# Single-layer trunk: gated linear recurrence, spatial gating, squared-ReLU MLP, final RMSNorm

A Trainium2 kernel in Tile, and a series of changes to it. Each change is traced through the code, then its result is given.

Weights stream through `item()`, which walks one list of items: it loads raw blocks some items ahead (`load_down` loads those of the down projection), splits each into an F32R high and low part, and hands them to TensorE, where three matmuls stand for one fp32 product. The first part runs the input projections, the spatial mixing, the recurrent scan, both branches and the output projection; squares, gates and norms run on ScalarE, VectorE and GpSimd, with `later` and `tick` spacing dependent work. The MLP works in four chunks of 1,024 hidden units, and each chunk's down projection uses seven block products `p1` to `p7`, whose weight sums rewrite the `dn_raw` tiles in place and whose factor sums go to `fs` tiles (`p5`, `p6`) or rewrite the `fa` tiles in place (`p3`, `p7`). After each product its PSUM bank, which may still hold earlier products, is added into a quarter of the `xk` tiles, and `last` squares the finished quarters, forms `r3` and writes the rows out. Dependencies follow the order in which the code emits accesses, so a rewrite emitted too early is honoured as written.

## The inputs

The reference program's inputs, by name, type and shape:

~~~text
x: float32 [1, 512, 1024]
norm_mix_g: float32 [1, 1024]
w_in: float32 [1, 1024, 6656]
conv_w: float32 [1, 4, 1280]
conv_b: float32 [1, 1280]
lru_w_a: float32 [1, 20, 64, 64]
lru_b_a: float32 [1, 20, 64]
lru_w_x: float32 [1, 20, 64, 64]
lru_b_x: float32 [1, 20, 64]
lru_lambda: float32 [1, 1280]
sgu_ln_g: float32 [1, 1024]
sgu_ln_b: float32 [1, 1024]
sgu_w_s: float32 [1, 8, 128, 128]
sgu_b_s: float32 [1, 8, 128]
w_branch_a: float32 [1, 1280, 1024]
w_branch_b: float32 [1, 1024, 1024]
w_out: float32 [1, 1024, 1024]
norm_ffn_g: float32 [1, 1024]
w_up: float32 [1, 1024, 4096]
w_down: float32 [1, 4096, 1024]
final_norm_g: float32 [1024]
~~~

## The kernel

This version passes the check below.

~~~python
from contextlib import ExitStack
import numpy as np
import concourse.bass as bass
import concourse.tile as tile
from concourse import mybir
from concourse.masks import make_identity
from concourse._compat import with_exitstack
F32 = mybir.dt.float32
F32R = mybir.dt.float32r
AF = mybir.ActivationFunctionType
ALU = mybir.AluOpType
P = 128
T = 512
D = 1024
KT = D // P
R = 1280
RT = R // P
NB = T // P
G = 8
FF = 4096
NCH = 4
FT = FF // NCH // P
EPS = 1e-6
UB = 8
WARM = 10
ORDER = (
    "gb0 x0 gb1 g0 gb2 x1 gb3 g1 gb4 x2 bb0 g2 bb1 x3 gb5 g3 bb2 x4 gb6 g4 bb3 x5 gb7 g5 bb4 x6 ga0 g6 "
    "bb5 x7 ga1 g7 bb6 x8 ga2 g8 bb7 x9 ga3 g9 ga4 ga5 ga6 ga7 ba0 ba1 ba2 ba3 ba4 ba5 ba6 ba7"
)
ORDER = [(s[:-1], int(s[-1])) for s in ORDER.split()]
C_GMIX = 0
C_GFFN = C_GMIX + KT
C_CW = C_GFFN + KT
C_CB = C_CW + 4 * RT
C_BA = C_CB + RT
C_BX = C_BA + RT
C_LAM = C_BX + RT
C_BS = C_LAM + RT
NPAR = C_BS + G
PRODUCTS = ("p1", "p2", "p5", "p6", "p3", "p7", "p4")
HK = KT // 2
HT = T // 2
AHEAD = 120
def mlp_steps():
    steps = [("up", 0, j) for j in range(FT)]
    for c in range(NCH):
        more = [("up", c + 1, j) for j in range(FT)] if c + 1 < NCH else []
        order = PRODUCTS if c + 1 < NCH else ("p2", "p1") + PRODUCTS[2:]
        for q in order:
            if c + 2 == NCH and q == "p4":
                steps += more
                more = []
            steps.append(("dn", c, q))
            n = 2 if c + 2 == NCH and q == "p3" else 1
            steps += more[:n]
            more = more[n:]
        steps += more
    return steps
@with_exitstack
def trunk(ctx: ExitStack, tc: tile.TileContext, xT, wall, wdn, lruw, wsT, par, ln, out):
    nc = tc.nc
    n_units = wall.shape[0]
    const = ctx.enter_context(tc.tile_pool(name="const", bufs=1))
    wp = ctx.enter_context(tc.tile_pool(name="wp", bufs=3))
    ps_stack = ExitStack()
    ps = ps_stack.enter_context(tc.tile_pool(name="ps", bufs=8, space=bass.MemoryType.PSUM, reuse_waits="tile"))
    padp = ctx.enter_context(tc.tile_pool(name="padp", bufs=1, side="right"))
    pad = padp.tile([P, 8], F32, name="pad")
    nc.vector.memset(pad, 0.0)
    x_stack, t_stack = ExitStack(), ExitStack()
    xp = x_stack.enter_context(tc.tile_pool(name="xp", bufs=24, side="right", reuse_waits="tile"))
    tp = t_stack.enter_context(tc.tile_pool(name="tp", bufs=52, reuse_waits="tile"))
    def t2(name, dt=F32, shape=None):
        return tp.tile(shape or [P, T], dt, tag="t2", name=name)
    def tx(name, dt=F32):
        return xp.tile([P, T], dt, tag="tx", name=name)
    def psum(name):
        return ps.tile([P, T], F32, tag="ps", name=name)
    par_sb = const.tile([P, NPAR], F32, name="par_sb")
    def pc(i):
        return par_sb[:, i : i + 1]
    ones = const.tile([P, P], F32, name="ones")
    nc.vector.memset(ones, 1.0 / D)
    warm = psum("warm")
    for _ in range(WARM):
        nc.tensor.matmul(warm[:, 0:P], ones, ones, start=True, stop=True)
    eps_t = const.tile([P, 1], F32, name="eps_t")
    nc.vector.memset(eps_t, EPS)
    first_table = const.tile([P, 1], F32, name="first_table")
    nc.scalar.activation(first_table, eps_t, AF.Sqrt)
    def split(src, hi, lo, scale=None):
        if scale is None:
            nc.scalar.activation(hi, src, AF.Copy)
            nc.vector.tensor_tensor(out=lo, in0=src, in1=hi.bitcast(F32), op=ALU.subtract)
        else:
            nc.scalar.activation(hi, src, AF.Copy, scale=scale)
            nc.vector.scalar_tensor_tensor(
                out=lo, in0=src, scalar=scale, in1=hi.bitcast(F32), op0=ALU.mult, op1=ALU.subtract
            )
    def parts(name, src, scale=None, shape=None, new=None):
        if new is None:
            hi, lo = t2(f"{name}h", F32R, shape), t2(f"{name}l", F32R, shape)
        else:
            hi, lo = new(f"{name}h", F32R), new(f"{name}l", F32R)
        split(src, hi, lo, scale)
        return hi, lo
    now = [0]
    due = {}
    mp = [None]
    def later(n, fn):
        due.setdefault(now[0] + n, []).append(fn)
    def tick():
        now[0] += 1
        for fn in due.pop(now[0], []):
            fn()
    n_first = n_units - NCH * FT
    items = [("u", u) for u in range(n_first)]
    steps = mlp_steps()
    for s in steps:
        if s[0] == "up":
            items.append(("u", n_first + s[1] * FT + s[2]))
        else:
            items += [("d", s[1], s[2], h) for h in range(2)]
    raws, ready, summed = {}, {}, set()
    dn_raw = {}
    pos = [0]
    def load_item(n, pieces=1):
        if n >= len(items) or items[n][0] != "u" or n in raws:
            return
        u = items[n][1]
        raws[n] = wp.tile([P, UB * P], F32, tag="wraw", name=f"wraw{u}")
        w = UB * P // pieces
        for i in range(pieces):
            nc.sync.dma_start(out=raws[n][:, i * w : (i + 1) * w], in_=wall[u][:, i * w : (i + 1) * w])
    def load_down(c, j):
        if c >= NCH:
            return
        q, h = ("b11", "b21", "b12", "b22")[j // 2], j % 2
        t = dn_raw[c, q, h] = mp[0].tile([P, 2 * T], F32, tag="raw", name=f"raw{c}{q}{h}", bufs=8)
        nc.sync.dma_start(out=t, in_=wdn[c, j])
    def sum_item(n):
        if n >= len(items) or items[n][0] != "d" or n in summed:
            return
        summed.add(n)
        _, c, q, h = items[n]
        terms = {
            "p5": ("b12", "b12", "b11"), "p6": ("b12", "b22", "b12"), "p7": ("b11", "b12", "b11"), "p4": ("b21", "b21", "b12")
        }.get(q)
        if terms:
            out_, in0, in1 = (dn_raw[c, x, h] for x in terms)
            nc.vector.tensor_tensor(out=out_, in0=in0, in1=in1, op=ALU.subtract)
    def by_dma(n):
        kind = items[n][0]
        return n >= n_first and (kind == "u" or (items[n][1] == NCH - 1 and items[n][2] in ("p2", "p6", "p3", "p4")))
    def split_item(n, pieces=1):
        if n >= len(items) or n in ready:
            return
        hi = wp.tile([P, UB * P], F32R, tag="whi", name=f"whi{n}", bufs=4)
        lo = wp.tile([P, UB * P], F32R, tag="wlo", name=f"wlo{n}", bufs=4)
        if items[n][0] == "u":
            src = raws.pop(n)
        else:
            _, c, q, h = items[n]
            sum_item(n)
            src = dn_raw[c, {"p1": "b11", "p2": "b21", "p5": "b12", "p6": "b12", "p3": "b22", "p7": "b11", "p4": "b21"}[q], h]
        if by_dma(n):
            nc.scalar.activation(hi, src, AF.Copy)
            nc.scalar.activation(lo, hi.bitcast(F32), AF.Copy, scale=-1.0)
            nc.gpsimd.dma_start(out=lo, in_=src, accum_op=ALU.add)
        else:
            w = UB * P // pieces
            for i in range(pieces):
                sl = slice(i * w, (i + 1) * w)
                split(src[:, sl], hi[:, sl], lo[:, sl])
        ready[n] = (hi, lo)
    prep = [None]
    def ahead_of(n, whole):
        if prep[0] is not None:
            prep[0](n, whole)
    def item():
        n = pos[0]
        pos[0] += 1
        ready.pop(n - 1, None)
        ahead = 3 if n < n_first - 1 else 4
        for i in range(6):
            ahead_of(n + i, i < 3)
            if i < ahead:
                split_item(n + i)
            else:
                sum_item(n + i)
        for i in range(ahead, 6):
            load_item(n + i)
        return ready[n]
    block = [UB, None]
    def blocks(n=1):
        if block[0] == UB:
            block[:] = [0, item()]
        sl = slice(block[0] * P, (block[0] + n) * P)
        block[0] += n
        return block[1][0][:, sl], block[1][1][:, sl]
    def mm3(acc, lhs, rhs, start, stop):
        nc.tensor.matmul(acc, lhs[0], rhs[0], start=start, stop=False)
        nc.tensor.matmul(acc, lhs[0], rhs[1], start=False, stop=False)
        nc.tensor.matmul(acc, lhs[1], rhs[0], start=False, stop=stop)
    def col_tile(name, mov):
        acc = psum(name)
        n = len(mov)
        for k in range(n):
            mm3(acc, blocks(), mov[k], k == 0, k == n - 1)
        return acc
    xts = [t2(f"xt{k}") for k in range(KT)]
    def load_x(k):
        nc.sync.dma_start(out=xts[k], in_=xT[k])
    nc.sync.dma_start(out=par_sb, in_=par)
    load_x(0)
    load_item(0, 2)
    load_x(1)
    load_x(2)
    load_item(1)
    load_x(3)
    load_x(4)
    load_item(2)
    for k in range(5, KT):
        load_x(k)
    xg = [None] * KT
    ssq = t2("ssq")
    def x_in(k):
        xg[k] = parts(f"xg{k}", xts[k], pc(C_GMIX + k), new=tx)
    def x_sq(k):
        if k == 0:
            nc.gpsimd.tensor_tensor(out=ssq, in0=xts[k], in1=xts[k], op=ALU.mult)
        else:
            sq = t2(f"sq{k}")
            nc.scalar.activation(sq, xts[k], AF.Square)
            nc.gpsimd.tensor_tensor(out=ssq, in0=ssq, in1=sq, op=ALU.add)
    with tc.manual_schedule():
        x_in(0)
        split_item(0, 2)
    r_tok = const.tile([P, NB], F32, name="r_tok")
    r_b = const.tile([P, T], F32, name="r_b")
    def rms_in():
        ms_t = psum("ms_t")
        for b in range(NB):
            nc.tensor.matmul(
                ms_t[:, 2 * b : 2 * b + 2], ssq[:, b * P : (b + 1) * P], ones[:, 0:2], start=True, stop=True
            )
        ms_b = psum("ms_b")
        nc.tensor.matmul(ms_b, ones, ssq, start=True, stop=True)
        nc.scalar.activation(
            r_tok, ms_t[:, 0 : 2 * NB].rearrange("p (b c) -> p b c", c=2)[:, :, 0], AF.Sqrt, bias=eps_t
        )
        nc.scalar.activation(r_b, ms_b, AF.Sqrt, bias=eps_t)
        nc.vector.reciprocal(r_tok, r_tok)
        nc.vector.reciprocal(r_b, r_b)
    def tok_half(name, h, mid=None):
        acc = [psum(f"{name}{h}_{b}") for b in range(NB)]
        for k in range(KT):
            if mid is not None:
                mid(k)
            w = blocks(4)
            for i, (wi, xi) in enumerate(((0, 0), (1, 0), (0, 1))):
                for b in range(NB):
                    nc.tensor.matmul(
                        acc[b], xg[k][xi][:, b * P : (b + 1) * P], w[wi],
                        start=k == 0 and i == 0, stop=k == KT - 1 and i == 2,
                    )
            if k % 2:
                tick()
        return acc
    def first(k):
        if k + 1 < KT:
            x_in(k + 1)
        if k < 6:
            x_sq(k)
        if k == 4:
            x_sq(6)
            x_sq(7)
        if k == KT - 1:
            rms_in()
    v_t = [[t2(f"v{b}_{h}") for h in range(2)] for b in range(NB)]
    u_t = [[tx(f"u{b}_{h}") for h in range(2)] for b in range(NB)]
    stats = const.tile([P, NB, 2, 6], F32, name="stats")
    mv = const.tile([P, NB, 2], F32, name="mv")
    rstd = const.tile([P, NB], F32, name="rstd")
    def v_out(h, acc):
        for b in range(NB):
            nc.scalar.activation(v_t[b][h], acc[b], AF.Gelu_apprx_tanh, scale=r_tok[:, b : b + 1])
            nc.vector.bn_stats(out=stats[:, b, h, :], in_=v_t[b][h])
    def v_stats():
        for b in range(NB):
            nc.vector.bn_aggr(out=mv[:, b, :], in_=stats[:, b, :, :].rearrange("p a c -> p (a c)"))
        nc.scalar.activation(rstd, mv[:, :, 1], AF.Sqrt, bias=eps_t)
        nc.vector.reciprocal(rstd, rstd)
    def u_out(h, acc):
        for b in range(NB):
            nc.scalar.activation(u_t[b][h], acc[b], AF.Gelu_apprx_tanh, scale=r_tok[:, b : b + 1])
    ln_sb = [[None, None], [None, None]]
    ws = []
    lw = []
    ident = const.tile([P, P], F32, name="ident")
    def side_loads():
        for i in range(2):
            for h in range(2):
                t = ln_sb[i][h] = t2(f"ln{i}_{h}")
                nc.scalar.dma_start(out=t, in_=ln[i : i + 1, h * T : (h + 1) * T].partition_broadcast(P))
        make_identity(nc, ident)
    def ws_in(i):
        raw = t2(f"wsr{i}")
        nc.scalar.dma_start(out=raw, in_=wsT[:, i * T : (i + 1) * T])
        nc.gpsimd.memset(raw.rearrange("p (g t) -> p g t", t=P)[64:128, :, 0:64], 0.0)
        later(1, lambda: ws.append(parts(f"ws{i}", raw)))
    def lw_in(i):
        raw = t2(f"lwr{i}")
        nc.scalar.dma_start(out=raw, in_=lruw[:, i * T : (i + 1) * T])
        later(1, lambda: lw.append(parts(f"lw{i}", raw)))
    def lru_block(j, n):
        s = (j % 2) * 2 + n
        return tuple(a[:, s * P : (s + 1) * P] for a in lw[j // 2])
    sp = const.tile([P, RT], F32, name="sp")
    ea = const.tile([P, RT], F32, name="ea")
    q = const.tile([P, RT], F32, name="q")
    q2 = const.tile([P, RT], F32, name="q2")
    cneg = const.tile([P, RT], F32, name="cneg")
    cpos = const.tile([P, RT], F32, name="cpos")
    def decay():
        lam = wp.tile([P, RT], F32, tag="wraw", name="lam")
        nc.sync.dma_start(out=lam, in_=par[:, C_LAM : C_LAM + RT])
        nc.scalar.activation(ea, lam, AF.Abs)
        nc.scalar.activation(ea, ea, AF.Exp, scale=-1.0)
        nc.vector.tensor_scalar(out=q, in0=ea, scalar1=2.0, scalar2=None, op0=ALU.add)
        nc.vector.reciprocal(q, q)
        nc.vector.tensor_tensor(out=q, in0=q, in1=ea, op=ALU.mult)
        nc.vector.tensor_tensor(out=q2, in0=q, in1=q, op=ALU.mult)
        nc.vector.memset(sp, 1.0 / 17.0)
        for n in range(15, 0, -2):
            nc.vector.tensor_tensor(out=sp, in0=sp, in1=q2, op=ALU.mult)
            nc.vector.tensor_scalar(out=sp, in0=sp, scalar1=1.0 / n, scalar2=None, op0=ALU.add)
        nc.vector.tensor_tensor(out=sp, in0=sp, in1=q, op=ALU.mult)
        nc.vector.tensor_scalar(out=q, in0=lam, scalar1=-1.0, scalar2=0.0, op0=ALU.mult, op1=ALU.max)
        nc.vector.scalar_tensor_tensor(out=sp, in0=sp, scalar=2.0, in1=q, op0=ALU.mult, op1=ALU.add)
        nc.vector.tensor_scalar(out=cneg, in0=sp, scalar1=-8.0, scalar2=None, op0=ALU.mult)
        nc.vector.tensor_scalar(out=cpos, in0=sp, scalar1=8.0, scalar2=None, op0=ALU.mult)
    vn = {}
    def norm_v(g):
        h, c0 = divmod(g * P, T)
        t = t2(f"vn{g}", F32, [P, NB, P])
        for b in range(NB):
            nc.vector.tensor_scalar(
                out=t[:, b, :], in0=v_t[b][h][:, c0 : c0 + P], scalar1=mv[:, b, 0:1], scalar2=rstd[:, b : b + 1],
                op0=ALU.subtract, op1=ALU.mult,
            )
        gl, bl = (ln_sb[i][h][:, c0 : c0 + P].unsqueeze(1).broadcast_to([P, NB, P]) for i in range(2))
        nc.vector.tensor_tensor(out=t, in0=t, in1=gl, op=ALU.mult)
        nc.vector.tensor_tensor(out=t, in0=t, in1=bl, op=ALU.add)
        vn[g] = parts(f"vn{g}", t, None, [P, NB, P])
    yb = [None] * G
    def mix(g):
        h, c0 = divmod(g * P, T)
        wg = tuple(a[:, (g % 4) * P : (g % 4 + 1) * P] for a in ws[g // 4])
        acc = psum(f"mix{g}")
        mm3(acc, wg, vn.pop(g), True, True)
        ybt = t2(f"ybt{g}", F32, [P, NB, P])
        for b in range(NB):
            nc.vector.scalar_tensor_tensor(
                out=ybt[:, b, :], in0=acc[:, b * P : (b + 1) * P], scalar=pc(C_BS + g),
                in1=u_t[b][h][:, c0 : c0 + P], op0=ALU.add, op1=ALU.mult,
            )
        def turn():
            tr = psum(f"ybT{g}")
            for b in range(NB):
                nc.tensor.transpose(tr[:, b * P : (b + 1) * P], ybt[:, b, :], ident)
            yb[g] = parts(f"yb{g}", tr)
        later(2, turn)
    acc = tok_half("v", 0, first)
    v_out(0, acc)
    later(1, side_loads)
    later(2, decay)
    later(3, lambda: ws_in(0))
    acc = tok_half("v", 1)
    v_out(1, acc)
    v_stats()
    for g in range(G):
        later(1 + g - g // 4, lambda g=g: norm_v(g))
    later(1, lambda: ws_in(1))
    later(5, lambda: lw_in(0))
    acc = tok_half("u", 0)
    u_out(0, acc)
    acc = tok_half("u", 1)
    u_out(1, acc)
    for g in range(G):
        later(1 + g, lambda g=g: mix(g))
    h_t, ya = [None] * RT, [None] * RT
    def x_out(j, acc):
        xrp = tp.tile([P, T + 4], F32, tag="xrp", name=f"xrp{j}", bufs=2)
        nc.gpsimd.memset(xrp[:, 0:4], 0.0)
        nc.vector.tensor_tensor(out=xrp[:, 4:], in0=acc, in1=r_b, op=ALU.mult)
        xr = t2(f"xr{j}")
        nc.vector.tensor_scalar(
            out=xr, in0=xrp[:, 1 : 1 + T], scalar1=pc(C_CW + j), scalar2=pc(C_CB + j), op0=ALU.mult, op1=ALU.add
        )
        for k in range(1, 4):
            nc.vector.scalar_tensor_tensor(
                out=xr, in0=xrp[:, 1 + k : 1 + k + T], scalar=pc(C_CW + k * RT + j), in1=xr, op0=ALU.mult, op1=ALU.add
            )
        ya_, yb_ = t2(f"xra{j}", F32R), t2(f"xrb{j}", F32R)
        lo_h, hi_h = slice(0, 64), slice(64, P)
        nc.scalar.activation(ya_[lo_h], xr[lo_h], AF.Copy)
        nc.scalar.activation(yb_[hi_h], xr[hi_h], AF.Copy)
        nc.vector.tensor_tensor(out=ya_[hi_h], in0=xr[lo_h], in1=ya_[lo_h].bitcast(F32), op=ALU.subtract)
        nc.vector.tensor_tensor(out=yb_[lo_h], in0=xr[hi_h], in1=yb_[hi_h].bitcast(F32), op=ALU.subtract)
        xs = (ya_, yb_)
        if j % 2 == 0 and j + 2 < RT:
            lw_in(j // 2 + 1)
        later(4, lambda: lru_gates(j, xr, xs))
    def lru_gates(j, xr, xs):
        acc = [psum(f"gate{j}_{n}") for n in range(2)]
        for n in range(2):
            w = lru_block(j, n)
            nc.tensor.matmul(acc[n], w[0], xs[n], start=True, stop=False)
            nc.tensor.matmul(acc[n], w[1], xs[n], start=False, stop=True)
        rg, ig = t2(f"rg{j}"), t2(f"ig{j}")
        lo_h, hi_h = slice(0, 64), slice(64, P)
        for dst, n, src, o, c in (
            (rg, 0, lo_h, lo_h, C_BA), (rg, 1, hi_h, hi_h, C_BA), (ig, 0, hi_h, lo_h, C_BX), (ig, 1, lo_h, hi_h, C_BX)
        ):
            nc.scalar.activation(dst[o], acc[n][src], AF.Sigmoid, bias=par_sb[o, c + j : c + j + 1])
        a, s, w = t2(f"a{j}"), t2(f"s{j}"), t2(f"w{j}")
        nc.scalar.activation(a, rg, AF.Exp, scale=cneg[:, j : j + 1])
        nc.scalar.activation(s, rg, AF.Tanh, scale=cpos[:, j : j + 1])
        nc.scalar.activation(w, a, AF.Square)
        nc.gpsimd.tensor_tensor(out=ig, in0=ig, in1=xr, op=ALU.mult)
        later(1, lambda: lru_norm(j, ig, a, s, w))
    def lru_norm(j, ig, a, s, w):
        nc.vector.scalar_tensor_tensor(out=w, in0=w, scalar=1.0, in1=s, op0=ALU.add, op1=ALU.mult)
        nc.scalar.activation(w, w, AF.Sqrt)
        later(1, lambda: lru_scan(j, ig, a, w))
    def lru_scan(j, ig, a, w):
        nc.vector.tensor_tensor(out=w, in0=w, in1=ig, op=ALU.mult)
        h_t[j] = t2(f"h{j}")
        nc.vector.tensor_tensor_scan(out=h_t[j], data0=a, data1=w, initial=0.0, op0=ALU.mult, op1=ALU.add)
    def g_out(j, acc):
        gr = t2(f"gr{j}")
        nc.vector.tensor_tensor(out=gr, in0=acc, in1=r_b, op=ALU.mult)
        nc.scalar.activation(gr, gr, AF.Gelu_apprx_tanh)
        def prod():
            nc.vector.tensor_tensor(out=gr, in0=gr, in1=h_t[j], op=ALU.mult)
            ya[j] = parts(f"ya{j}", gr)
        later(5, prod)
    sig = {}
    mg = [None] * KT
    def gate_out(kind, j, acc):
        gs = sig[kind, j] = t2(f"{kind}s{j}")
        nc.vector.tensor_tensor(out=gs, in0=acc, in1=r_b, op=ALU.mult)
        nc.scalar.activation(gs, gs, AF.Sigmoid)
    def branch_b_out(j, acc):
        gs = sig["gb", j]
        nc.vector.tensor_tensor(out=gs, in0=acc, in1=gs, op=ALU.mult)
    def branch_a_out(j, acc):
        gs = sig["ga", j]
        nc.vector.tensor_tensor(out=gs, in0=acc, in1=gs, op=ALU.mult)
        nc.vector.tensor_tensor(out=gs, in0=gs, in1=sig["gb", j], op=ALU.add)
        mg[j] = parts(f"mg{j}", gs)
    for kind, j in ORDER:
        acc = col_tile(f"{kind}{j}", {"bb": yb, "ba": ya}.get(kind, xg))
        if kind == "x":
            x_out(j, acc)
        elif kind == "g":
            g_out(j, acc)
        elif kind == "bb":
            branch_b_out(j, acc)
        elif kind == "ba":
            branch_a_out(j, acc)
        else:
            gate_out(kind, j, acc)
        tick()
    x_stack.close()
    x2p = ctx.enter_context(tc.tile_pool(name="x2p", bufs=24, side="right", reuse_waits="tile"))
    def t2x(name, dt=F32):
        return x2p.tile([P, T], dt, tag="t2x", name=name)
    x2, x2g = [], []
    ssq2 = t2("ssq2")
    for j in range(KT):
        xt = t2x(f"xres{j}")
        nc.scalar.dma_start(out=xt, in_=xT[j])
        acc = col_tile(f"o{j}", mg)
        nc.vector.tensor_tensor(out=xt, in0=acc, in1=xt, op=ALU.add)
        x2g.append(parts(f"x2{j}", xt, pc(C_GFFN + j), new=t2x))
        x2.append(xt)
        if j == 0:
            nc.scalar.activation(ssq2, xt, AF.Square)
        else:
            sq = t2(f"sqb{j}")
            nc.scalar.activation(sq, xt, AF.Square)
            nc.gpsimd.tensor_tensor(out=ssq2, in0=ssq2, in1=sq, op=ALU.add)
        tick()
    r2_b = const.tile([P, T], F32, name="r2_b")
    def rms_ffn():
        ms2 = pe.tile([P, T], F32, tag="e", name="ms2")
        nc.tensor.matmul(ms2, ones, ssq2, start=True, stop=True)
        nc.scalar.activation(r2_b, ms2, AF.Sqrt, bias=eps_t)
        nc.vector.reciprocal(r2_b, r2_b)
    later(1, rms_ffn)
    xk = [[None, None] for _ in range(NB)]
    def turn_x2(b, h):
        tr = pe.tile([P, T], F32, tag="e", name=f"x2T{b}_{h}")
        for i in range(HK):
            nc.tensor.transpose(tr[:, i * P : (i + 1) * P], x2[h * HK + i][:, b * P : (b + 1) * P], ident)
        xk[b][h] = mp[0].tile([P, T], F32, tag="xk", name=f"xk{b}_{h}", bufs=2 * NB)
        nc.scalar.activation(xk[b][h], tr, AF.Copy)
    made = [0] * NCH
    def up_out(c, j, name, acc):
        a = a_[c]
        made[c] += 1
        kh, kk = divmod(j, HK)
        if kk == 0:
            t = mp[0].tile([P, 2, HK, HT], F32, tag="fa", name=name, bufs=4)
            a[f"a1{kh + 1}"], a[f"a2{kh + 1}"] = t[:, 0], t[:, 1]
            a[kh] = t
        t = a[kh][:, :, kk, :]
        nc.vector.scalar_tensor_tensor(
            out=t, in0=acc.rearrange("p (a t) -> p a t", a=2), scalar=0.0,
            in1=r2_b.rearrange("p (a t) -> p a t", a=2), op0=ALU.max, op1=ALU.mult,
        )
        nc.scalar.activation(t, t, AF.Square)
    def up(c, j):
        acc = pu.tile([P, T], F32, tag="up", name=f"up{c}_{j}")
        for k in range(KT):
            mm3(acc, blocks(), x2g[k], k == 0, k == KT - 1)
        if c == 0:
            later(1, lambda: up_out(c, j, f"f{c}_{j}", acc))
            later(1, lambda: turn_x2(*divmod(j, 2)))
        else:
            up_out(c, j, f"f{c}_{j}", acc)
        load_down(*divmod(c * FT + j, FT))
        tick()
    fsum, fac, bank = set(), {}, {}
    def factor_sum(c, q):
        if (c, q) in fsum:
            return
        fsum.add((c, q))
        a = a_[c]
        if q in ("p5", "p6"):
            a["s" + q[1]] = mp[0].tile([P, HK, HT], F32, tag="fs", name=f"s{c}{q}", bufs=2)
        for out_, in0, in1, op in {
            "p5": [("s5", "a21", "a22", ALU.add)],
            "p6": [("s6", "s5", "a11", ALU.subtract)],
            "p3": [("a12", "a12", "s6", ALU.subtract)],
            "p7": [("a11", "a11", "a21", ALU.subtract)],
        }.get(q, []):
            nc.vector.tensor_tensor(out=a[out_], in0=a[in0], in1=a[in1], op=op)
    def factor(c, q):
        if (c, q) in fac:
            return
        factor_sum(c, q)
        src = a_[c][{"p1": "a11", "p2": "a12", "p5": "s5", "p6": "s6", "p3": "a12", "p7": "a11", "p4": "a22"}[q]]
        hi, lo = (mp[0].tile([P, HK, HT], F32R, tag=f"f{x}", name=f"f{x}{c}{q}", bufs=2) for x in "hl")
        split(src, hi, lo)
        fac[c, q] = (hi, lo)
    def hidden(n, whole):
        if n < len(items) and items[n][0] == "d" and items[n][3] == 0:
            c, q = items[n][1:3]
            if made[c] >= (HK if q == "p1" else FT):
                (factor if whole else factor_sum)(c, q)
    def down(c, q, done):
        k = {"p1": "d", "p6": "d", "p7": "d", "p4": "d", "p2": "e", "p5": "e", "p3": "e"}[q]
        first = q in ("p1", "p2", "p5")
        if first:
            bank[k] = [(pd if k == "d" else pe).tile([P, T], F32, tag=k, name=f"{q}{c}_{j}") for j in range(2)]
        w = [item(), None]
        fh, fl = fac[c, q]
        def mm(j, h):
            for kk in range(2 * h, 2 * h + 2):
                lhs = tuple(x[:, kk, j * P : (j + 1) * P] for x in (fh, fl))
                rhs = tuple(x[:, (kk - 2 * h) * T : (kk - 2 * h + 1) * T] for x in w[h])
                for n, (li, ri) in enumerate(((0, 0), (0, 1), (1, 0))):
                    nc.tensor.matmul(
                        bank[k][j], lhs[li], rhs[ri], start=first and kk == 0 and n == 0,
                        stop=kk == HK - 1 and n == 2, skip_group_check=True,
                    )
        mm(0, 0)
        mm(1, 0)
        w[1] = item()
        mm(0, 1)
        mm(1, 1)
        th, nh = {"p1": (0, 0), "p2": (0, 0), "p5": (1, 1), "p6": (0, 1), "p3": (0, 1), "p7": (1, 1), "p4": (1, 0)}[q]
        for j in range(2):
            x = xk[2 * th + j][nh]
            with tc.high_priority(offset=AHEAD):
                nc.vector.tensor_tensor(out=x, in0=bank[k][j], in1=x, op=ALU.add)
        done(q)
    gfin, og = [None], [None, None]
    s3 = const.tile([P, NB, 2], F32, name="s3")
    r3 = const.tile([P, NB], F32, name="r3")
    def square(b, h):
        if (b, h) in ((0, 0), (2, 1)):
            og[b // 2] = mp[0].tile([P, 2, 2, T], F32, tag="fa", name=f"o{b // 2}", bufs=4)
        nc.scalar.activation(og[b // 2][:, b % 2, h], xk[b][h], AF.Square, accum_out=s3[:, b, h : h + 1])
    def finish(b):
        nc.vector.tensor_tensor(out=r3[:, b : b + 1], in0=s3[:, b, 0:1], in1=s3[:, b, 1:2], op=ALU.add)
        nc.scalar.activation(r3[:, b : b + 1], r3[:, b : b + 1], AF.Sqrt, bias=eps_t, scale=1.0 / D)
        nc.vector.reciprocal(r3[:, b : b + 1], r3[:, b : b + 1])
        for h in range(2):
            o = og[b // 2][:, b % 2, h]
            nc.vector.scalar_tensor_tensor(
                out=o, in0=xk[b][h], scalar=r3[:, b : b + 1], in1=gfin[0][:, h * T : (h + 1) * T],
                op0=ALU.mult, op1=ALU.mult,
            )
            (nc.sync, nc.scalar)[h].dma_start(out=out[b * P : (b + 1) * P, h * T : (h + 1) * T], in_=o)
    def last(q):
        for b, h in {"p1": [(0, 0), (1, 0)], "p3": [(0, 1), (1, 1)], "p7": [(2, 1), (3, 1)], "p4": [(2, 0), (3, 0)]}.get(q, []):
            square(b, h)
        for b in {"p3": (0, 1), "p4": (2, 3)}.get(q, ()):
            finish(b)
    t_stack.close()
    ps_stack.close()
    pd = ctx.enter_context(tc.tile_pool(name="pd", bufs=2, space=bass.MemoryType.PSUM, reuse_waits="tile"))
    pe = ctx.enter_context(tc.tile_pool(name="pe", bufs=4, space=bass.MemoryType.PSUM, reuse_waits="tile"))
    pu = ctx.enter_context(tc.tile_pool(name="pu", bufs=2, space=bass.MemoryType.PSUM, reuse_waits="tile"))
    mp[0] = ctx.enter_context(tc.tile_pool(name="mp", bufs=1, reuse_waits="tile"))
    gfin[0] = mp[0].tile([P, D], F32, tag="gfin", name="gfin")
    nc.scalar.dma_start(out=gfin[0], in_=ln[2:3, :].partition_broadcast(P))
    a_ = [{} for _ in range(NCH)]
    prep[0] = hidden
    for step in steps:
        if step[0] == "up":
            up(*step[1:])
        else:
            down(*step[1:], last if step[1] == NCH - 1 else lambda q: None)
    assert pos[0] == len(items) and block[0] == UB
def _blocks(w, cols):
    k = w.shape[0] // P
    return [w[i * P : (i + 1) * P, c : c + P] for c in cols for i in range(k)]
def _layout(i):
    w_in, w_a, w_b, w_o, w_up, w_dn = (
        np.asarray(i[n])[0] for n in ("w_in", "w_branch_a", "w_branch_b", "w_out", "w_up", "w_down")
    )
    o_g, o_u, o_v, o_ga, o_gb = R, 2 * R, 2 * R + D, 2 * R + 2 * D, 2 * R + 3 * D
    bl = []
    for o in (o_v, o_u):
        for h in range(2):
            for k in range(KT):
                bl += [w_in[k * P : (k + 1) * P, o + h * T + c * P : o + h * T + (c + 1) * P] for c in range(4)]
    srcs = {"x": (w_in, 0), "g": (w_in, o_g), "ga": (w_in, o_ga), "gb": (w_in, o_gb), "bb": (w_b, 0), "ba": (w_a, 0)}
    for kind, j in ORDER:
        w, o = srcs[kind]
        bl += _blocks(w, [o + j * P])
    bl += _blocks(w_o, range(0, D, P))
    bl += _blocks(w_up, range(0, FF, P))
    wall = np.stack(bl).reshape(-1, UB, P, P).transpose(0, 2, 1, 3).reshape(-1, P, UB * P)
    wdn = w_dn.reshape(NCH, 2, 2, 2, P, 2, T).transpose(0, 1, 5, 2, 4, 3, 6).reshape(NCH, 2, 2, 2, P, 2 * T)
    wdn = wdn.transpose(0, 2, 1, 3, 4, 5).reshape(NCH, 8, P, 2 * T)
    lruw = np.zeros((P, 2 * RT, P), np.float32)
    for n, name in enumerate(("lru_w_a", "lru_w_x")):
        w = np.asarray(i[name])[0]
        for j in range(RT):
            for s in (slice(0, 64), slice(64, P)):
                lruw[s, 2 * j, n * 64 : n * 64 + 64] = w[2 * j]
                lruw[s, 2 * j + 1, 64 - n * 64 : P - n * 64] = w[2 * j + 1]
    def cols(a):
        return np.asarray(a).reshape(-1, P).T
    par = np.concatenate(
        [
            cols(i["norm_mix_g"]), cols(i["norm_ffn_g"]), cols(i["conv_w"]),
            cols(i["conv_b"]), cols(i["lru_b_a"]), cols(i["lru_b_x"]), cols(i["lru_lambda"]), cols(i["sgu_b_s"]),
        ],
        axis=1,
    )
    return {
        "xT": np.asarray(i["x"])[0].T.reshape(KT, P, T),
        "wall": wall,
        "wdn": wdn,
        "lruw": lruw.reshape(P, -1),
        "wsT": np.asarray(i["sgu_w_s"])[0].transpose(2, 0, 1).reshape(P, -1),
        "par": par,
        "ln": np.concatenate([np.asarray(i["sgu_ln_g"]), np.asarray(i["sgu_ln_b"]), np.asarray(i["final_norm_g"])[None]], axis=0),
    }
def kernel(**inputs):
    import concourse.bacc as bacc
    from concourse.bass_utils import run_bass_kernel_spmd
    nc = bacc.Bacc("TRN2", target_bir_lowering=False, num_devices=1)
    arrays, args = {}, []
    for name, a in _layout(inputs).items():
        a = np.ascontiguousarray(a)
        arrays[f"in_{name}"] = a
        args.append(nc.dram_tensor(f"in_{name}", a.shape, mybir.dt.from_np(a.dtype), kind="ExternalInput").ap())
    args.append(nc.dram_tensor("out_y", (T, D), F32, kind="ExternalOutput").ap())
    with tile.TileContext(nc, schedule_with_timeline_sim=True) as tc:
        trunk(tc, *args)
    r = run_bass_kernel_spmd(nc, [arrays], core_ids=[0])
    return np.asarray(r.results[0]["out_y"])[None]
~~~

## The check

Each version is built for the chip and then run in the instruction-level simulator with its race detector on. The run must end, and the outputs must be finite and agree with the reference within bounds. A version can fail by a data race (a PSUM bank conflict among them), a semaphore race, a deadlock, NaN or inf, wrong values, a read of memory that it has not written, or a refusal by the build. The simulator fills memory that was never written with NaN and refuses most reads of bytes that still belong to an earlier tile. Tile gives a tile its slot at its first write; tiles of one tag take their slots in the order in which the code first writes them, while other ready work may be reordered; a deadlock over slots is found when the kernel is built.

## Change 1, to the kernel above

~~~diff
--- before.py
+++ after.py
@@ -182,11 +182,12 @@
         pos[0] += 1
         ready.pop(n - 1, None)
         ahead = 3 if n < n_first - 1 else 4
-        for i in range(6):
-            ahead_of(n + i, i < 3)
+        for i in range(7):
             if i < ahead:
+                ahead_of(n + i, True)
                 split_item(n + i)
             else:
+                ahead_of(n + i, False)
                 sum_item(n + i)
         for i in range(ahead, 6):
             load_item(n + i)
~~~

The change widens the loop in `item()` from six items to seven and makes `ahead_of` build whole factors for every item that `split_item` covers. Two things are to be checked: whether the two slots each of tags `fh` and `fl` can serve factors built that early, and whether each `dn_raw` tile is split for its own product before a later product's `sum_item` rewrites it.

Tags `fh` and `fl` have `bufs=2`. The last chunk has no up steps, so count from its first item m: `p2` is m and m+1, `p1` m+2 and m+3, `p5` m+4 and m+5, `p6` m+6 and m+7. The call n = m+1 now builds `p5`'s factor, a third tile, before `p2`'s `mm(0, 1)` and `mm(1, 1)`. Those matmuls read `p2`'s factor and item m+1, split at n = m-2, and wait on nothing of `p5`. They finish, the slot comes free, and this place holds.

Tile `b12` is rewritten twice: `p5` makes it b12 - b11, then `p6` makes it b22 - b12. `p5`'s split must read it in between. At n = m, `range(7)` reaches i = 6, so `sum_item` emits `p6`'s rewrite for h = 0. `p5`'s h = 0 is i = 4, not below `ahead` = 4, so it is only summed.

Its split comes at n = m+1, i = 3, and reads `p6`'s sum. The half h = 1 follows one call later. `p5`'s product therefore uses `p6`'s weights and enters `xk[2][1]` and `xk[3][1]`, and through bank `e` under `p3` also `xk[0][1]` and `xk[1][1]`.

Verdict: it gives wrong values.

Result: the version gave wrong values.

~~~text
output 0 (1, 512, 1024): relative error 8.174e-01 (under 2e-2 is asked for); farthest at (0, 365, 608): -34.27052307128906 for 13.4562349319458
~~~

## Change 2, to the kernel above

~~~diff
--- before.py
+++ after.py
@@ -182,11 +182,10 @@
         pos[0] += 1
         ready.pop(n - 1, None)
         ahead = 3 if n < n_first - 1 else 4
-        for i in range(6):
-            ahead_of(n + i, i < 3)
-            if i < ahead:
-                split_item(n + i)
-            else:
+        for i in range(ahead):
+            split_item(n + i)
+        for i in range(ahead, 9):
+            if i < ahead + 2 or items[min(n + i, len(items) - 1)][2:3] == ("p5",):
                 sum_item(n + i)
         for i in range(ahead, 6):
             load_item(n + i)
@@ -533,11 +532,7 @@
             up_out(c, j, f"f{c}_{j}", acc)
         load_down(*divmod(c * FT + j, FT))
         tick()
-    fsum, fac, bank = set(), {}, {}
-    def factor_sum(c, q):
-        if (c, q) in fsum:
-            return
-        fsum.add((c, q))
+    def factor(c, q):
         a = a_[c]
         if q in ("p5", "p6"):
             a["s" + q[1]] = mp[0].tile([P, HK, HT], F32, tag="fs", name=f"s{c}{q}", bufs=2)
@@ -548,26 +543,27 @@
             "p7": [("a11", "a11", "a21", ALU.subtract)],
         }.get(q, []):
             nc.vector.tensor_tensor(out=a[out_], in0=a[in0], in1=a[in1], op=op)
-    def factor(c, q):
-        if (c, q) in fac:
-            return
-        factor_sum(c, q)
-        src = a_[c][{"p1": "a11", "p2": "a12", "p5": "s5", "p6": "s6", "p3": "a12", "p7": "a11", "p4": "a22"}[q]]
+        src = a[{"p1": "a11", "p2": "a12", "p5": "s5", "p6": "s6", "p3": "a12", "p7": "a11", "p4": "a22"}[q]]
         hi, lo = (mp[0].tile([P, HK, HT], F32R, tag=f"f{x}", name=f"f{x}{c}{q}", bufs=2) for x in "hl")
         split(src, hi, lo)
-        fac[c, q] = (hi, lo)
-    def hidden(n, whole):
-        if n < len(items) and items[n][0] == "d" and items[n][3] == 0:
-            c, q = items[n][1:3]
-            if made[c] >= (HK if q == "p1" else FT):
-                (factor if whole else factor_sum)(c, q)
-    def down(c, q, done):
+        return hi, lo
+    fac, bank = {}, {}
+    def ahead_of(i):
+        for s in steps[i + 1 :]:
+            if s[0] == "dn":
+                c, q = s[1:]
+                if (c, q) not in fac and made[c] >= (HK if q == "p1" else FT):
+                    fac[c, q] = factor(c, q)
+                return
+    def down(i, c, q, done):
+        if (c, q) not in fac:
+            fac[c, q] = factor(c, q)
         k = {"p1": "d", "p6": "d", "p7": "d", "p4": "d", "p2": "e", "p5": "e", "p3": "e"}[q]
         first = q in ("p1", "p2", "p5")
         if first:
             bank[k] = [(pd if k == "d" else pe).tile([P, T], F32, tag=k, name=f"{q}{c}_{j}") for j in range(2)]
         w = [item(), None]
-        fh, fl = fac[c, q]
+        fh, fl = fac.pop((c, q))
         def mm(j, h):
             for kk in range(2 * h, 2 * h + 2):
                 lhs = tuple(x[:, kk, j * P : (j + 1) * P] for x in (fh, fl))
@@ -582,32 +578,32 @@
         w[1] = item()
         mm(0, 1)
         mm(1, 1)
+        ahead_of(i)
         th, nh = {"p1": (0, 0), "p2": (0, 0), "p5": (1, 1), "p6": (0, 1), "p3": (0, 1), "p7": (1, 1), "p4": (1, 0)}[q]
         for j in range(2):
             x = xk[2 * th + j][nh]
             with tc.high_priority(offset=AHEAD):
                 nc.vector.tensor_tensor(out=x, in0=bank[k][j], in1=x, op=ALU.add)
         done(q)
-    gfin, og = [None], [None, None]
+    gfin = [None]
     s3 = const.tile([P, NB, 2], F32, name="s3")
     r3 = const.tile([P, NB], F32, name="r3")
     def square(b, h):
-        if (b, h) in ((0, 0), (2, 1)):
-            og[b // 2] = mp[0].tile([P, 2, 2, T], F32, tag="fa", name=f"o{b // 2}", bufs=4)
-        nc.scalar.activation(og[b // 2][:, b % 2, h], xk[b][h], AF.Square, accum_out=s3[:, b, h : h + 1])
+        sq = mp[0].tile([P, T], F32, tag="fs", name=f"sqc{b}_{h}", bufs=2)
+        nc.scalar.activation(sq, xk[b][h], AF.Square, accum_out=s3[:, b, h : h + 1])
     def finish(b):
         nc.vector.tensor_tensor(out=r3[:, b : b + 1], in0=s3[:, b, 0:1], in1=s3[:, b, 1:2], op=ALU.add)
         nc.scalar.activation(r3[:, b : b + 1], r3[:, b : b + 1], AF.Sqrt, bias=eps_t, scale=1.0 / D)
         nc.vector.reciprocal(r3[:, b : b + 1], r3[:, b : b + 1])
         for h in range(2):
-            o = og[b // 2][:, b % 2, h]
+            o = mp[0].tile([P, T], F32, tag="fa", name=f"o{b}_{h}", bufs=4)
             nc.vector.scalar_tensor_tensor(
                 out=o, in0=xk[b][h], scalar=r3[:, b : b + 1], in1=gfin[0][:, h * T : (h + 1) * T],
                 op0=ALU.mult, op1=ALU.mult,
             )
             (nc.sync, nc.scalar)[h].dma_start(out=out[b * P : (b + 1) * P, h * T : (h + 1) * T], in_=o)
     def last(q):
-        for b, h in {"p1": [(0, 0), (1, 0)], "p3": [(0, 1), (1, 1)], "p7": [(2, 1), (3, 1)], "p4": [(2, 0), (3, 0)]}.get(q, []):
+        for b, h in {"p2": [(0, 0), (1, 0)], "p3": [(0, 1), (1, 1)], "p7": [(2, 1), (3, 1)], "p4": [(2, 0), (3, 0)]}.get(q, []):
             square(b, h)
         for b in {"p3": (0, 1), "p4": (2, 3)}.get(q, ()):
             finish(b)
@@ -620,12 +616,12 @@
     gfin[0] = mp[0].tile([P, D], F32, tag="gfin", name="gfin")
     nc.scalar.dma_start(out=gfin[0], in_=ln[2:3, :].partition_broadcast(P))
     a_ = [{} for _ in range(NCH)]
-    prep[0] = hidden
-    for step in steps:
+    for i, step in enumerate(steps):
         if step[0] == "up":
             up(*step[1:])
-        else:
-            down(*step[1:], last if step[1] == NCH - 1 else lambda q: None)
+            ahead_of(i)
+        else:
+            down(i, *step[1:], last if step[1] == NCH - 1 else lambda q: None)
     assert pos[0] == len(items) and block[0] == UB
 def _blocks(w, cols):
     k = w.shape[0] // P
~~~

The change builds factors in `ahead_of` after each step, sums `p5` weights earlier, and moves the closing squares and outputs to `fs` and `fa` tiles, with the first squares at `p2`. Two things are to be checked: whether `xk[0][0]` and `xk[1][0]` hold every product's contribution when `square` reads them, and whether `b11` and `b12` are loaded when the earlier `sum_item` runs.

`mlp_steps` still gives the last chunk the order `("p2", "p1") + PRODUCTS[2:]`. Both `p1` and `p2` have (th, nh) = (0, 0), so both add into `xk[0][0]` and `xk[1][0]`. `last` now lists `"p2": [(0, 0), (1, 0)]`. In `p2`'s step `down` adds `p2`'s bank and calls `done(q)`, which emits the two squares. `p1`'s add is emitted one step later, and as a write after a read it stays behind them.

So `s3[:, 0, 0:1]` and `s3[:, 1, 0:1]` lack `p1` of the last chunk: 512 of the 4,096 hidden units over columns 0 to 511. At `p3`, `finish(0)` and `finish(1)` turn these sums into `r3` and scale `xk` tiles that do hold `p1`. Rows 0 to 255 are scaled by a wrong norm in all columns.

The earlier sum of `p5` reaches i = 8. Eight items before `p5`'s h = 0 stands `up(c, 6)` in every chunk, and h = 1 is reached at `up(c, 7)`. `load_down` has by then run for j = 0 to 5, which covers `b11` (0, 1) and `b12` (4, 5), so that place holds.

Verdict: it gives wrong values.

Result: the version gave wrong values.

~~~text
output 0 (1, 512, 1024): relative error 2.278e-02 (under 2e-2 is asked for); farthest at (0, 254, 103): 38.324371337890625 for 36.25181579589844
~~~

## Change 3, to the kernel above

~~~diff
--- before.py
+++ after.py
@@ -592,15 +592,14 @@
     s3 = const.tile([P, NB, 2], F32, name="s3")
     r3 = const.tile([P, NB], F32, name="r3")
     def square(b, h):
-        if (b, h) in ((0, 0), (2, 1)):
-            og[b // 2] = mp[0].tile([P, 2, 2, T], F32, tag="fa", name=f"o{b // 2}", bufs=4)
-        nc.scalar.activation(og[b // 2][:, b % 2, h], xk[b][h], AF.Square, accum_out=s3[:, b, h : h + 1])
+        sq = mp[0].tile([P, T], F32, tag="fs", name=f"sqc{b}_{h}", bufs=2)
+        nc.scalar.activation(sq, xk[b][h], AF.Square, accum_out=s3[:, b, h : h + 1])
     def finish(b):
         nc.vector.tensor_tensor(out=r3[:, b : b + 1], in0=s3[:, b, 0:1], in1=s3[:, b, 1:2], op=ALU.add)
         nc.scalar.activation(r3[:, b : b + 1], r3[:, b : b + 1], AF.Sqrt, bias=eps_t, scale=1.0 / D)
         nc.vector.reciprocal(r3[:, b : b + 1], r3[:, b : b + 1])
         for h in range(2):
-            o = og[b // 2][:, b % 2, h]
+            o = mp[0].tile([P, T], F32, tag="fa", name=f"o{b}_{h}", bufs=4)
             nc.vector.scalar_tensor_tensor(
                 out=o, in0=xk[b][h], scalar=r3[:, b : b + 1], in1=gfin[0][:, h * T : (h + 1) * T],
                 op0=ALU.mult, op1=ALU.mult,
~~~

The change writes the closing squares to scratch tiles of tag `fs` and gives each half row of output its own `fa` tile, in place of the two `og` tiles. Two things are to be checked: whether the `sqc` tiles can get `fs` slots while `s6` still has readers to come, and whether the eight output tiles can get `fa` slots while `a22` is still needed.

Count from the last chunk's first item m: `p2` m, `p1` m+2, `p5` m+4, `p6` m+6, `p3` m+8, `p7` m+10, `p4` m+12. `s5` is first written at n = m-1 and `s6` at n = m+1, so both `fs` slots are taken before `last("p1")` emits `sqc0_0` and `sqc1_0` after call m+3, and no sum queues behind a square. `s5`'s readers, the `s6` sum and `p5`'s factor at m+2, are already emitted, so its slot frees. `sqc0_0` has no reader and hands the slot on when its Square ends. `p6`'s factor at m+4 still reads `s6`; it waits on `p1`'s freed `fh` and `fl` slots and on no `sqc` tile.

Tag `fa` has four slots. At `last("p3")`, after call m+9, chunk 2's two tiles have no readers left, and the tile of `a11` and `a21` was last read by `p7`'s factor at m+8. Three outputs fit there, and the fourth can take a slot whose output DMA has ended. `a22` is read by `p4`'s factor at m+10, which waits on no output tile. `p4`'s four outputs follow that read. No circle forms.

Verdict: it passes the check.

Result: the version passed the check.

## Change 4, on top of change 3

~~~diff
--- before.py
+++ after.py
@@ -45,15 +45,10 @@
     steps = [("up", 0, j) for j in range(FT)]
     for c in range(NCH):
         more = [("up", c + 1, j) for j in range(FT)] if c + 1 < NCH else []
-        order = PRODUCTS if c + 1 < NCH else ("p2", "p1") + PRODUCTS[2:]
-        for q in order:
-            if c + 2 == NCH and q == "p4":
-                steps += more
-                more = []
+        for q in PRODUCTS:
             steps.append(("dn", c, q))
-            n = 2 if c + 2 == NCH and q == "p3" else 1
-            steps += more[:n]
-            more = more[n:]
+            steps += more[:1]
+            more = more[1:]
         steps += more
     return steps
 @with_exitstack
@@ -64,9 +59,6 @@
     wp = ctx.enter_context(tc.tile_pool(name="wp", bufs=3))
     ps_stack = ExitStack()
     ps = ps_stack.enter_context(tc.tile_pool(name="ps", bufs=8, space=bass.MemoryType.PSUM, reuse_waits="tile"))
-    padp = ctx.enter_context(tc.tile_pool(name="padp", bufs=1, side="right"))
-    pad = padp.tile([P, 8], F32, name="pad")
-    nc.vector.memset(pad, 0.0)
     x_stack, t_stack = ExitStack(), ExitStack()
     xp = x_stack.enter_context(tc.tile_pool(name="xp", bufs=24, side="right", reuse_waits="tile"))
     tp = t_stack.enter_context(tc.tile_pool(name="tp", bufs=52, reuse_waits="tile"))
@@ -173,21 +165,15 @@
                 sl = slice(i * w, (i + 1) * w)
                 split(src[:, sl], hi[:, sl], lo[:, sl])
         ready[n] = (hi, lo)
-    prep = [None]
-    def ahead_of(n, whole):
-        if prep[0] is not None:
-            prep[0](n, whole)
     def item():
         n = pos[0]
         pos[0] += 1
         ready.pop(n - 1, None)
-        ahead = 3 if n < n_first - 1 else 4
-        for i in range(6):
-            ahead_of(n + i, i < 3)
-            if i < ahead:
-                split_item(n + i)
-            else:
-                sum_item(n + i)
+        ahead = 3
+        for i in range(ahead):
+            split_item(n + i)
+        for i in range(ahead, ahead + 2):
+            sum_item(n + i)
         for i in range(ahead, 6):
             load_item(n + i)
         return ready[n]
@@ -533,11 +519,7 @@
             up_out(c, j, f"f{c}_{j}", acc)
         load_down(*divmod(c * FT + j, FT))
         tick()
-    fsum, fac, bank = set(), {}, {}
-    def factor_sum(c, q):
-        if (c, q) in fsum:
-            return
-        fsum.add((c, q))
+    def factor(c, q):
         a = a_[c]
         if q in ("p5", "p6"):
             a["s" + q[1]] = mp[0].tile([P, HK, HT], F32, tag="fs", name=f"s{c}{q}", bufs=2)
@@ -548,26 +530,27 @@
             "p7": [("a11", "a11", "a21", ALU.subtract)],
         }.get(q, []):
             nc.vector.tensor_tensor(out=a[out_], in0=a[in0], in1=a[in1], op=op)
-    def factor(c, q):
-        if (c, q) in fac:
-            return
-        factor_sum(c, q)
-        src = a_[c][{"p1": "a11", "p2": "a12", "p5": "s5", "p6": "s6", "p3": "a12", "p7": "a11", "p4": "a22"}[q]]
+        src = a[{"p1": "a11", "p2": "a12", "p5": "s5", "p6": "s6", "p3": "a12", "p7": "a11", "p4": "a22"}[q]]
         hi, lo = (mp[0].tile([P, HK, HT], F32R, tag=f"f{x}", name=f"f{x}{c}{q}", bufs=2) for x in "hl")
         split(src, hi, lo)
-        fac[c, q] = (hi, lo)
-    def hidden(n, whole):
-        if n < len(items) and items[n][0] == "d" and items[n][3] == 0:
-            c, q = items[n][1:3]
-            if made[c] >= (HK if q == "p1" else FT):
-                (factor if whole else factor_sum)(c, q)
-    def down(c, q, done):
+        return hi, lo
+    fac, bank = {}, {}
+    def ahead_of(i):
+        for s in steps[i + 1 :]:
+            if s[0] == "dn":
+                c, q = s[1:]
+                if (c, q) not in fac and made[c] >= (HK if q == "p1" else FT):
+                    fac[c, q] = factor(c, q)
+                return
+    def down(i, c, q, done):
+        if (c, q) not in fac:
+            fac[c, q] = factor(c, q)
         k = {"p1": "d", "p6": "d", "p7": "d", "p4": "d", "p2": "e", "p5": "e", "p3": "e"}[q]
         first = q in ("p1", "p2", "p5")
         if first:
             bank[k] = [(pd if k == "d" else pe).tile([P, T], F32, tag=k, name=f"{q}{c}_{j}") for j in range(2)]
         w = [item(), None]
-        fh, fl = fac[c, q]
+        fh, fl = fac.pop((c, q))
         def mm(j, h):
             for kk in range(2 * h, 2 * h + 2):
                 lhs = tuple(x[:, kk, j * P : (j + 1) * P] for x in (fh, fl))
@@ -582,13 +565,14 @@
         w[1] = item()
         mm(0, 1)
         mm(1, 1)
+        ahead_of(i)
         th, nh = {"p1": (0, 0), "p2": (0, 0), "p5": (1, 1), "p6": (0, 1), "p3": (0, 1), "p7": (1, 1), "p4": (1, 0)}[q]
         for j in range(2):
             x = xk[2 * th + j][nh]
             with tc.high_priority(offset=AHEAD):
                 nc.vector.tensor_tensor(out=x, in0=bank[k][j], in1=x, op=ALU.add)
         done(q)
-    gfin, og = [None], [None, None]
+    gfin = [None]
     s3 = const.tile([P, NB, 2], F32, name="s3")
     r3 = const.tile([P, NB], F32, name="r3")
     def square(b, h):
@@ -606,7 +590,7 @@
             )
             (nc.sync, nc.scalar)[h].dma_start(out=out[b * P : (b + 1) * P, h * T : (h + 1) * T], in_=o)
     def last(q):
-        for b, h in {"p1": [(0, 0), (1, 0)], "p3": [(0, 1), (1, 1)], "p7": [(2, 1), (3, 1)], "p4": [(2, 0), (3, 0)]}.get(q, []):
+        for b, h in {"p2": [(0, 0), (1, 0)], "p3": [(0, 1), (1, 1)], "p7": [(2, 1), (3, 1)], "p4": [(2, 0), (3, 0)]}.get(q, []):
             square(b, h)
         for b in {"p3": (0, 1), "p4": (2, 3)}.get(q, ()):
             finish(b)
@@ -619,12 +603,12 @@
     gfin[0] = mp[0].tile([P, D], F32, tag="gfin", name="gfin")
     nc.scalar.dma_start(out=gfin[0], in_=ln[2:3, :].partition_broadcast(P))
     a_ = [{} for _ in range(NCH)]
-    prep[0] = hidden
-    for step in steps:
+    for i, step in enumerate(steps):
         if step[0] == "up":
             up(*step[1:])
-        else:
-            down(*step[1:], last if step[1] == NCH - 1 else lambda q: None)
+            ahead_of(i)
+        else:
+            down(i, *step[1:], last if step[1] == NCH - 1 else lambda q: None)
     assert pos[0] == len(items) and block[0] == UB
 def _blocks(w, cols):
     k = w.shape[0] // P
~~~

The change uses `PRODUCTS` in every chunk, drops `pad`, fixes `ahead` at 3, builds factors one product ahead, and moves the first squares to `p2`. Two things are to be checked: whether `xk[0][0]` and `xk[1][0]` are final when `square` reads them, and whether each `dn_raw` tile is split for its product before `sum_item` rewrites it under the shorter window.

`down` emits the two adds into `xk` before `done(q)`. Only `p1` and `p2` have (th, nh) = (0, 0), and `PRODUCTS` puts `p1` first, so at `"p2"` both adds of the last chunk precede `square(0, 0)` and `square(1, 0)`. The quarter (0, 1) gets `p6` and `p3` and is squared at `p3`; (1, 1) gets `p5` and `p7` and is squared at `p7`; (1, 0) is added to only at `p4`. Every quarter is final when squared.

Each call splits n to n+2 and then sums n+3 and n+4. The tight pair is `p5` and `p6` on `b12`, two items apart in the last chunk: when `p6` is n+4, `p5` is n+2 and was split in the loop above. `p1` precedes `p7`, and `p2` precedes `p4`, by at least ten items, so `b11` and `b21` are split long before their rewrites.

In tag `fs` the order is `s5`, `sqc0_0`, `sqc1_0`, `s6`. `s5` keeps one slot for the `s6` sum; the squares have no reader, so the other slot passes through both to `s6`. Each factor is built after the previous product's matmuls, so two `fh` and `fl` slots suffice.

Verdict: it passes the check.

Result: the version passed the check.

## Change 5, on top of change 4

~~~diff
--- before.py
+++ after.py
@@ -141,29 +141,21 @@
         if terms:
             out_, in0, in1 = (dn_raw[c, x, h] for x in terms)
             nc.vector.tensor_tensor(out=out_, in0=in0, in1=in1, op=ALU.subtract)
-    def by_dma(n):
-        kind = items[n][0]
-        return n >= n_first and (kind == "u" or (items[n][1] == NCH - 1 and items[n][2] in ("p2", "p6", "p3", "p4")))
     def split_item(n, pieces=1):
         if n >= len(items) or n in ready:
             return
-        hi = wp.tile([P, UB * P], F32R, tag="whi", name=f"whi{n}", bufs=4)
-        lo = wp.tile([P, UB * P], F32R, tag="wlo", name=f"wlo{n}", bufs=4)
+        hi = wp.tile([P, UB * P], F32R, tag="whi", name=f"whi{n}")
+        lo = wp.tile([P, UB * P], F32R, tag="wlo", name=f"wlo{n}")
         if items[n][0] == "u":
             src = raws.pop(n)
         else:
             _, c, q, h = items[n]
             sum_item(n)
             src = dn_raw[c, {"p1": "b11", "p2": "b21", "p5": "b12", "p6": "b12", "p3": "b22", "p7": "b11", "p4": "b21"}[q], h]
-        if by_dma(n):
-            nc.scalar.activation(hi, src, AF.Copy)
-            nc.scalar.activation(lo, hi.bitcast(F32), AF.Copy, scale=-1.0)
-            nc.gpsimd.dma_start(out=lo, in_=src, accum_op=ALU.add)
-        else:
-            w = UB * P // pieces
-            for i in range(pieces):
-                sl = slice(i * w, (i + 1) * w)
-                split(src[:, sl], hi[:, sl], lo[:, sl])
+        w = UB * P // pieces
+        for i in range(pieces):
+            sl = slice(i * w, (i + 1) * w)
+            split(src[:, sl], hi[:, sl], lo[:, sl])
         ready[n] = (hi, lo)
     def item():
         n = pos[0]
~~~

The change gives `whi` and `wlo` the pool's three slots instead of four and makes `split_item` use `split` for every item, without the accumulating DMA. Two things are to be checked: whether the last matmuls on an item's `hi` and `lo` precede the split that needs their slots, and whether `split` has read each `wraw` or `dn_raw` source before it is rewritten.

`ahead` is 3, so the call for item n splits up to n+2, and with three slots that split needs the slot of item n-1. For an up or column tile, `blocks()` calls `item()` only when `block[0] == UB`, after all eight blocks of n-1 have had their matmuls emitted; `tok_half` uses up its two groups of four likewise. In `down`, `mm(0, 0)` and `mm(1, 0)` read `w[0]` before `w[1] = item()`, and the later matmuls read only `w[1]`. Every reader of item n-1 is thus emitted before the split that takes its slot. Item n itself was split two calls earlier, so no matmul waits on the new split.

`wraw` has three slots. A call splits n to n+2 first, then loads n+3 to n+5; the load of n+5 waits for the `hi` copy and the `lo` subtraction, both readers of the source in the slot that it takes. For `dn_raw`, `p6`'s sum at n+4 follows `p5`'s split at n+2 in the same call, and `p7` and `p4` rewrite `b11` and `b21` at least eight calls after `p1` and `p2` were split. A next chunk's load takes a `raw` slot only after its tile's accessors finish.

Verdict: it passes the check.

Result: the version passed the check.
